# Output projection split by token block and column half, layer norm pipelined per token block, and the branch outputs spread over four PSUM banks

A Trainium2 kernel in raw Bass, reviewed for correctness before it was run.

## The reference

~~~python
import math
import jax, jax.numpy as jnp
from jax import lax
import numpy as np
D_MODEL = 1024
BATCH = 1
SEQ = 256
DEPTH = 2
SSM_WIDTH = 256
SSM_GROUP = 16
SSM_GROUPS = SSM_WIDTH // SSM_GROUP
SSM_STATE = 64
HGRN_HEADS = 4
HGRN_DK = 64
HGRN_DV = 64
HGRN_WIDTH = HGRN_HEADS * HGRN_DV
HGRN_CHUNK = 64
ATT_HEADS = 8
ATT_HEAD_DIM = 64
ATT_WIDTH = ATT_HEADS * ATT_HEAD_DIM
ATT_Q_RANK = 256
ATT_KV_RANK = 128
IDX_HEADS = 4
IDX_DIM = 64
TOPK_MAX = 256
Q_BLOCK = 128
MASK_VALUE = -1e30
N_BRANCHES = 3
FFN_DENSE = 2816
N_EXPERTS = 8
TOP_K = 2
FFN_EXPERT = 3584
N_DENSE_LAYERS = (DEPTH + 1) // 2
N_MOE_LAYERS = DEPTH // 2
DEEPNORM_ALPHA = (2 * DEPTH) ** 0.25
DEEPNORM_BETA = (8 * DEPTH) ** -0.25
LN_EPS = 1e-5
RMS_EPS = 1e-6
F_MIN = 1e-12
IN_SPLITS = (SSM_WIDTH,
             HGRN_HEADS * HGRN_DK,
             HGRN_HEADS * HGRN_DK,
             HGRN_WIDTH,
             HGRN_WIDTH,
             ATT_Q_RANK,
             ATT_KV_RANK,
             IDX_DIM,
             IDX_HEADS,
             N_BRANCHES * D_MODEL)
N_IN = sum(IN_SPLITS)
kernel_name = 'hybrid_s5_hgrn2_dsa_deepnorm_moe'
def layer_norm(x, g, b):
    xf = x.astype(jnp.float32)
    mu = jnp.mean(xf, axis=-1, keepdims=True)
    var = jnp.mean(jnp.square(xf - mu), axis=-1, keepdims=True)
    return ((xf - mu) * lax.rsqrt(var + LN_EPS) * g + b).astype(x.dtype)
def rms_norm(x, g):
    xf = x.astype(jnp.float32)
    return (xf * lax.rsqrt(jnp.mean(xf * xf, axis=-1, keepdims=True) + RMS_EPS) * g).astype(x.dtype)
def swiglu(x, wg, wu, wd):
    return (jax.nn.silu(x @ wg) * (x @ wu)) @ wd
def _ssm_combine(e1, e2):
    a1r, a1i, b1r, b1i = e1
    a2r, a2i, b2r, b2i = e2
    return (a2r * a1r - a2i * a1i,
            a2r * a1i + a2i * a1r,
            a2r * b1r - a2i * b1i + b2r,
            a2r * b1i + a2i * b1r + b2i)
def s5_branch(u, log_dt, lam_re, lam_im, b_re, b_im, c_re, c_im, d_skip, w_glu, b_glu, w_out):
    f32 = jnp.float32
    bsz, seq, _ = u.shape
    uf = u.astype(f32)
    ug = uf.reshape(bsz, seq, SSM_GROUPS, SSM_GROUP)
    lre, lim = lam_re.astype(f32), lam_im.astype(f32)
    dt = jnp.exp(log_dt.astype(f32))[:, None]
    mag = jnp.exp(lre * dt)
    ang = lim * dt
    a_re, a_im = mag * jnp.cos(ang), mag * jnp.sin(ang)
    den = lre * lre + lim * lim
    coef_re = ((a_re - 1.0) * lre + a_im * lim) / den
    coef_im = (a_im * lre - (a_re - 1.0) * lim) / den
    br, bi = b_re.astype(f32), b_im.astype(f32)
    bb_re = coef_re[..., None] * br - coef_im[..., None] * bi
    bb_im = coef_re[..., None] * bi + coef_im[..., None] * br
    bu_re = jnp.einsum('bsgc,gpc->bsgp', ug, bb_re)
    bu_im = jnp.einsum('bsgc,gpc->bsgp', ug, bb_im)
    ar = jnp.broadcast_to(a_re, bu_re.shape)
    ai = jnp.broadcast_to(a_im, bu_re.shape)
    _, _, h_re, h_im = lax.associative_scan(_ssm_combine, (ar, ai, bu_re, bu_im), axis=1)
    y = (jnp.einsum('bsgp,gcp->bsgc', h_re, c_re.astype(f32))
         - jnp.einsum('bsgp,gcp->bsgc', h_im, c_im.astype(f32)))
    y = y.reshape(bsz, seq, SSM_WIDTH) + d_skip.astype(f32) * uf
    y = jax.nn.gelu(y)
    y = y * jax.nn.sigmoid(y @ w_glu.astype(f32) + b_glu.astype(f32))
    return y.astype(u.dtype) @ w_out
def hgrn2_branch(q, f_logit, i_in, g_out, lower_bound, norm_g, w_out):
    f32 = jnp.float32
    bsz, seq, _ = q.shape
    nc = seq // HGRN_CHUNK
    def heads(t, dim):
        return jnp.moveaxis(t.astype(f32).reshape(bsz, nc, HGRN_CHUNK, HGRN_HEADS, dim), 1, 0)
    z = f_logit.astype(f32)
    lb = lower_bound.astype(f32)
    f = lb + (1.0 - lb) * jax.nn.sigmoid(z)
    log_f = jnp.log(jnp.maximum(f, F_MIN))
    k_in = (1.0 - lb) * jax.nn.sigmoid(-z)
    qh, kh, vh = heads(q, HGRN_DK), heads(k_in, HGRN_DK), heads(i_in, HGRN_DV)
    bcum = jnp.cumsum(heads(log_f, HGRN_DK), axis=2)
    causal = jnp.tril(jnp.ones((HGRN_CHUNK, HGRN_CHUNK), dtype=bool))[None, :, :, None, None]
    def step(state, inp):
        qc, kc, vc, bc = inp
        o_inter = jnp.einsum('bthk,bhkv->bthv', qc * jnp.exp(bc), state)
        diff = bc[:, :, None] - bc[:, None, :]
        decay = jnp.where(causal, jnp.exp(jnp.where(causal, diff, 0.0)), 0.0)
        att = jnp.einsum('bthk,bshk,btshk->bhts', qc, kc, decay)
        o_intra = jnp.einsum('bhts,bshv->bthv', att, vc)
        b_last = bc[:, -1]
        state = (jnp.exp(b_last)[..., None] * state
                 + jnp.einsum('bshk,bshv->bhkv', kc * jnp.exp(b_last[:, None] - bc), vc))
        return state, o_inter + o_intra
    s0 = jnp.zeros((bsz, HGRN_HEADS, HGRN_DK, HGRN_DV), f32)
    _, o = lax.scan(step, s0, (qh, kh, vh, bcum))
    o = jnp.moveaxis(o, 0, 1).reshape(bsz, seq, HGRN_HEADS, HGRN_DV)
    o = rms_norm(o, norm_g).reshape(bsz, seq, HGRN_WIDTH) * jax.nn.silu(g_out.astype(f32))
    return o.astype(q.dtype) @ w_out
def dsa_branch(c_q, c_kv, k_idx, w_idx, q_norm_g, kv_norm_g, w_uq, w_qidx, w_ukv, w_out):
    f32 = jnp.float32
    bsz, seq, _ = c_q.shape
    n_sel = min(TOPK_MAX, seq // 4)
    cq = rms_norm(c_q, q_norm_g)
    ckv = rms_norm(c_kv, kv_norm_g)
    q = (cq @ w_uq).reshape(bsz, seq, ATT_HEADS, ATT_HEAD_DIM)
    q_idx = (cq @ w_qidx).reshape(bsz, seq, IDX_HEADS, IDX_DIM)
    kv = (ckv @ w_ukv).reshape(bsz, seq, 2, ATT_HEADS, ATT_HEAD_DIM)
    k, v = kv[:, :, 0], kv[:, :, 1]
    kid = k_idx.astype(f32)
    w = w_idx.astype(f32) * IDX_HEADS ** -0.5
    slopes = 2.0 ** (-8.0 * jnp.arange(1, ATT_HEADS + 1, dtype=f32) / ATT_HEADS)
    key_pos = jnp.arange(seq)
    nb = seq // Q_BLOCK
    def blocks(t):
        return jnp.moveaxis(t.reshape(bsz, nb, Q_BLOCK, *t.shape[2:]), 1, 0)
    def attend(inp):
        qb, qib, wb, start = inp
        q_pos = start + jnp.arange(Q_BLOCK)
        s_idx = jnp.einsum('bthd,bsd->bths', qib.astype(f32), kid) * IDX_DIM ** -0.5
        score = jnp.einsum('bths,bth->bts', jax.nn.relu(s_idx), wb)
        score = jnp.where(key_pos[None, None, :] <= q_pos[None, :, None], score, MASK_VALUE)
        _, sel = lax.top_k(score, n_sel)
        valid = sel <= q_pos[None, :, None]
        k_sel = jax.vmap(lambda kk, ii: kk[ii])(k, sel)
        v_sel = jax.vmap(lambda vv, ii: vv[ii])(v, sel)
        logits = jnp.einsum('bthd,btkhd->bthk', qb.astype(f32), k_sel.astype(f32)) * ATT_HEAD_DIM ** -0.5
        dist = (q_pos[None, :, None] - sel).astype(f32)
        logits = logits - slopes[None, None, :, None] * dist[:, :, None, :]
        logits = jnp.where(valid[:, :, None, :], logits, MASK_VALUE)
        p = jax.nn.softmax(logits, axis=-1)
        return jnp.einsum('bthk,btkhd->bthd', p, v_sel.astype(f32))
    starts = jnp.arange(nb) * Q_BLOCK
    o = lax.map(attend, (blocks(q), blocks(q_idx), blocks(w), starts))
    o = jnp.moveaxis(o, 0, 1).reshape(bsz, seq, ATT_WIDTH)
    return o.astype(c_q.dtype) @ w_out
def moe_ffn(x, router, wg, wu, wd):
    bsz, seq, d = x.shape
    xt = x.reshape(bsz * seq, d)
    logits = (xt @ router).astype(jnp.float32)
    top_val, top_idx = lax.top_k(logits, TOP_K)
    top_w = jax.nn.softmax(top_val, axis=-1)
    out = jnp.zeros((bsz * seq, d), jnp.float32)
    for e in range(N_EXPERTS):
        gate_e = jnp.sum(jnp.where(top_idx == e, top_w, 0.0), axis=-1)
        out = out + gate_e[:, None] * swiglu(xt, wg[e], wu[e], wd[e])
    return out.astype(x.dtype).reshape(bsz, seq, d)
def setup_inputs(seed: int = 0) -> dict:
    key = jax.random.key(seed)
    ks = jax.random.split(key, 40)
    f32 = jnp.float32
    def nrm(i, shape, scale):
        return jax.random.normal(ks[i], shape, f32) * scale
    G, P = SSM_GROUPS, SSM_STATE
    lam_im0 = jnp.broadcast_to(jnp.pi * jnp.arange(P, dtype=f32), (DEPTH, G, P))
    return {
        'x': nrm(0, (BATCH, SEQ, D_MODEL), 1.0),
        'w_in': nrm(1, (DEPTH, D_MODEL, N_IN), D_MODEL ** -0.5),
        'ssm_log_dt': jax.random.uniform(ks[2], (DEPTH, G), f32, math.log(1e-3), math.log(1e-1)),
        'ssm_lambda_re': -0.5 + nrm(3, (DEPTH, G, P), 0.01),
        'ssm_lambda_im': lam_im0 + nrm(4, (DEPTH, G, P), 0.01),
        'ssm_b_re': nrm(5, (DEPTH, G, P, SSM_GROUP), (2 * SSM_GROUP) ** -0.5),
        'ssm_b_im': nrm(6, (DEPTH, G, P, SSM_GROUP), (2 * SSM_GROUP) ** -0.5),
        'ssm_c_re': nrm(7, (DEPTH, G, SSM_GROUP, P), (2 * P) ** -0.5),
        'ssm_c_im': nrm(8, (DEPTH, G, SSM_GROUP, P), (2 * P) ** -0.5),
        'ssm_d': nrm(9, (DEPTH, SSM_WIDTH), 1.0),
        'ssm_w_glu': nrm(10, (DEPTH, SSM_WIDTH, SSM_WIDTH), SSM_WIDTH ** -0.5),
        'ssm_b_glu': nrm(11, (DEPTH, SSM_WIDTH), 0.01),
        'ssm_w_out': nrm(12, (DEPTH, SSM_WIDTH, D_MODEL), SSM_WIDTH ** -0.5 * DEEPNORM_BETA),
        'hgrn_lb_logits': nrm(13, (DEPTH, HGRN_HEADS * HGRN_DK), 1.0),
        'hgrn_norm_g': 1.0 + nrm(14, (DEPTH, HGRN_DV), 0.01),
        'hgrn_w_out': nrm(15, (DEPTH, HGRN_WIDTH, D_MODEL), HGRN_WIDTH ** -0.5 * DEEPNORM_BETA),
        'attn_q_norm_g': 1.0 + nrm(16, (DEPTH, ATT_Q_RANK), 0.01),
        'attn_kv_norm_g': 1.0 + nrm(17, (DEPTH, ATT_KV_RANK), 0.01),
        'attn_w_uq': nrm(18, (DEPTH, ATT_Q_RANK, ATT_WIDTH), ATT_Q_RANK ** -0.5),
        'attn_w_qidx': nrm(19, (DEPTH, ATT_Q_RANK, IDX_HEADS * IDX_DIM), ATT_Q_RANK ** -0.5),
        'attn_w_ukv': nrm(20, (DEPTH, ATT_KV_RANK, 2 * ATT_WIDTH), ATT_KV_RANK ** -0.5),
        'attn_w_out': nrm(21, (DEPTH, ATT_WIDTH, D_MODEL), ATT_WIDTH ** -0.5 * DEEPNORM_BETA),
        'w_o': nrm(22, (DEPTH, D_MODEL, D_MODEL), D_MODEL ** -0.5 * DEEPNORM_BETA),
        'ln_g': 1.0 + nrm(23, (DEPTH, 2, D_MODEL), 0.01),
        'ln_b': nrm(24, (DEPTH, 2, D_MODEL), 0.01),
        'ffn_w_gate': nrm(25, (N_DENSE_LAYERS, D_MODEL, FFN_DENSE), D_MODEL ** -0.5),
        'ffn_w_up': nrm(26, (N_DENSE_LAYERS, D_MODEL, FFN_DENSE), D_MODEL ** -0.5),
        'ffn_w_down': nrm(27, (N_DENSE_LAYERS, FFN_DENSE, D_MODEL), FFN_DENSE ** -0.5 * DEEPNORM_BETA),
        'moe_router': nrm(28, (N_MOE_LAYERS, D_MODEL, N_EXPERTS), D_MODEL ** -0.5),
        'moe_w_gate': nrm(29, (N_MOE_LAYERS, N_EXPERTS, D_MODEL, FFN_EXPERT), D_MODEL ** -0.5),
        'moe_w_up': nrm(30, (N_MOE_LAYERS, N_EXPERTS, D_MODEL, FFN_EXPERT), D_MODEL ** -0.5),
        'moe_w_down': nrm(31, (N_MOE_LAYERS, N_EXPERTS, FFN_EXPERT, D_MODEL), FFN_EXPERT ** -0.5 * DEEPNORM_BETA),
    }
def reference(x, w_in, ssm_log_dt, ssm_lambda_re, ssm_lambda_im, ssm_b_re, ssm_b_im, ssm_c_re, ssm_c_im,
              ssm_d, ssm_w_glu, ssm_b_glu, ssm_w_out, hgrn_lb_logits, hgrn_norm_g, hgrn_w_out,
              attn_q_norm_g, attn_kv_norm_g, attn_w_uq, attn_w_qidx, attn_w_ukv, attn_w_out, w_o,
              ln_g, ln_b, ffn_w_gate, ffn_w_up, ffn_w_down, moe_router, moe_w_gate, moe_w_up, moe_w_down):
    bsz, seq, _ = x.shape
    split_at = np.cumsum(IN_SPLITS)[:-1].tolist()
    lb_soft = jax.nn.softmax(hgrn_lb_logits.astype(jnp.float32), axis=0)
    lower_bounds = jnp.concatenate([jnp.zeros_like(lb_soft[:1]), jnp.cumsum(lb_soft[1:], axis=0)], axis=0)
    h = x
    for l in range(DEPTH):
        proj = h @ w_in[l]
        u, hq, hf, hi, hg, cq, ckv, kidx, widx, gates = jnp.split(proj, split_at, axis=-1)
        y_ssm = s5_branch(u, ssm_log_dt[l], ssm_lambda_re[l], ssm_lambda_im[l], ssm_b_re[l], ssm_b_im[l],
                          ssm_c_re[l], ssm_c_im[l], ssm_d[l], ssm_w_glu[l], ssm_b_glu[l], ssm_w_out[l])
        y_hg = hgrn2_branch(hq, hf, hi, hg, lower_bounds[l], hgrn_norm_g[l], hgrn_w_out[l])
        y_att = dsa_branch(cq, ckv, kidx, widx, attn_q_norm_g[l], attn_kv_norm_g[l],
                           attn_w_uq[l], attn_w_qidx[l], attn_w_ukv[l], attn_w_out[l])
        g = jax.nn.sigmoid(gates.astype(jnp.float32)).reshape(bsz, seq, N_BRANCHES, D_MODEL)
        mixed = g[:, :, 0] * y_ssm + g[:, :, 1] * y_hg + g[:, :, 2] * y_att
        mix_out = mixed.astype(h.dtype) @ w_o[l]
        h = layer_norm(DEEPNORM_ALPHA * h + mix_out, ln_g[l, 0], ln_b[l, 0])
        if l % 2 == 0:
            ffn = swiglu(h, ffn_w_gate[l // 2], ffn_w_up[l // 2], ffn_w_down[l // 2])
        else:
            ffn = moe_ffn(h, moe_router[l // 2], moe_w_gate[l // 2], moe_w_up[l // 2], moe_w_down[l // 2])
        h = layer_norm(DEEPNORM_ALPHA * h + ffn, ln_g[l, 1], ln_b[l, 1])
    return h
_drawn_inputs = setup_inputs
def setup_inputs(seed=0):
    import zlib
    import numpy as np
    out = dict(_drawn_inputs(seed))
    spreads = {}
    factors = {'ssm_log_dt': 49.672,
     'ssm_lambda_re': 64.0,
     'ssm_lambda_im': 51.256,
     'ssm_b_re': 64.0,
     'ssm_b_im': 64.0,
     'ssm_c_re': 64.0,
     'ssm_c_im': 62.32,
     'ssm_w_glu': 2.738,
     'ssm_b_glu': 25.764,
     'hgrn_norm_g': 8.0,
     'attn_q_norm_g': 5.484,
     'attn_kv_norm_g': 8.0}
    for name, (base, spread) in spreads.items():
        noise = np.random.default_rng([zlib.crc32(name.encode()), seed]).standard_normal(out[name].shape)
        drawn = base * np.exp(spread * noise) if base else spread * noise
        out[name] = __import__('jax').numpy.asarray(drawn.astype(out[name].dtype))
    for name, factor in factors.items():
        out[name] = (out[name] * factor).astype(out[name].dtype)
    return out
~~~

## The kernel before

This version passed the check below.

Parts that the change does not touch are left out, as marked.

~~~python
import math
from contextlib import ExitStack
import concourse.bass as bass
from concourse import mybir
F32 = mybir.dt.float32
F32R = mybir.dt.float32r
I32 = mybir.dt.int32
U8 = mybir.dt.uint8
ALU = mybir.AluOpType
ACT = mybir.ActivationFunctionType
AX_X = mybir.AxisListType.X
P = 128
T, D, DEPTH = 256, 1024, 2
TB = T // P
KD = D // P
SSM_W, SSM_G, SSM_C, SSM_N = 256, 16, 16, 64
STILES = SSM_G * SSM_N // P
HG_H, HG_K = 4, 64
AH, AD = 8, 64
IH = 4
N_SEL = 64
MASK = -1e30
TAKEN = -3e38
FFN_D, FFN_E, NE = 2816, 3584, 8
ALPHA = (2 * DEPTH) ** 0.25
COL_Q, COL_F, COL_V, COL_G, COL_CQ, COL_KV, COL_GATE = 256, 512, 768, 1024, 1280, 1536, 1732
N_KVI = 128 + 64 + 4
SLOT = 2048
RAW, SPLIT = 6, 3
CAP = 128
MAGIC = 1.5 * 2.0 ** 23
TWO_PI = (6.28125, 0.0019350051879882812, 2 * math.pi - 6.28125 - 0.0019350051879882812)
CH_FFN = FFN_D // 256
GR_MOE = FFN_E // 512
def psum_plan():
# ... lines 36 to 40 left out
    for l in range(DEPTH):
# ... lines 42 to 65 left out
                use(3, "o", l, 0)
        use(4, "o", l, 1)
        use(6, "ho", l)
        for pr in range(4):
            use((0, 2)[pr % 2], "bu", l, pr, 0), use((1, 3)[pr % 2], "bu", l, pr, 1)
            if pr == 0:
                use(5, "gate", l, 9)
            if pr == 1:
                use(7, "oT", l, 0), use(5, "oT", l, 1)
                use(6, "gate", l, 10)
            if pr == 2:
                use(5, "hoT", l)
                use(7, "gate", l, 11)
        use(4, "ssy", l)
        for q in range(4):
            use((5, 6)[q % 2], "y", l, 1, q)
        for q in range(4):
            use((5, 6)[q % 2], "y", l, 2, q)
        use(7, "glu", l)
        for q in range(4):
            use((5, 6)[q % 2], "y", l, 0, q)
        for c in range(4):
            use(c, "wo", l, c)
        for g in range(4):
            use(4 + g, "hT", l, 0, g)
        if l == 0:
            for tb in range(TB):
                for hf in range(2):
                    use(4 + 2 * tb + hf, "fd", tb, hf)
            for c in range(CH_FFN):
                use(c % 2, "fg", c), use(2 + c % 2, "fu", c)
            for g in range(4):
                use(g, "hT", l, 1, g)
        else:
            use(0, "router"), use(1, "rank")
    seen, plan = [0] * 8, {}
# ... lines 102 to 106 left out
def hybrid_kernel(nc, x, w_in, log_dt, lam_re, lam_im, b_re, b_im, c_re, c_im, ssm_d, w_glu, b_glu, ssm_w_out,
# ... lines 108 to 111 left out
    def tiles(src, r0, k, c0, n):
        return src[r0:r0 + k * P, c0:c0 + n].rearrange("(k p) n -> p k n", p=P)
    for l in range(DEPTH):
        for name, c0, n in (("cq", COL_CQ, 256), ("kvi", COL_KV, N_KVI), ("u", 0, 256), ("hq", COL_Q, 256),
                            ("hf", COL_F, 256), ("hv", COL_V, 256), ("hg", COL_G, 256)):
# ... lines 117 to 144 left out
    N_JOBS = len(jobs)
    split_names = [n for n, _ in jobs if n[0] in ("fg", "fu", "fd")]
    split_at = {name: m for m, name in enumerate(split_names)}
    N_SPLIT = len(split_names)
# ... lines 149 to 154 left out
    N_MOE = len(moe_jobs)
# ... lines 156 to 158 left out
    with ctx:
# ... lines 160 to 172 left out
        def S(name):
            if name not in sems:
                sems[name] = ctx.enter_context(nc.semaphore(name))
            return sems[name]
        bank = [ctx.enter_context(nc.psum_tensor(f"bank{b}", [P, 512], F32))[:, :] for b in range(8)]
# ... lines 178 to 286 left out
        MS, MEAN, RMS = stat[:, 0:4], stat[:, 4:8], stat[:, 8:12]
# ... lines 288 to 295 left out
        LAYER = lambda l: l + 1
# ... lines 297 to 363 left out
        def run_pass(eng, second, start, body):
            start(Expert(second, None))
            with nc.Fori(0, NE - 1, engines=[eng.engine], hint_back_edge=True) as e:
                body(Expert(second, e))
            body(Expert(second, NE - 1, last=True))
        def moe_slot(j):
            s = (N_JOBS + j) % RAW
            return s, j // RAW
        last_use = {"uq": ("qi",), "ukv": ("v", 1), "glu": ("glu",)}
        def released(eng, n):
            name = jobs[n][0]
            if name in split_at:
                eng.wait_ge(S("lo_full"), split_at[name] + 1)
                return
            kind, l = name[:2]
            label = name
            if kind == "wout":
                label = ("y", l, name[2], 3)
            elif kind in last_use:
                label = (last_use[kind][0], l) + last_use[kind][1:]
            full(eng, *label)
        PER_SLOT = N_MOE // RAW
        block = ctx.enter_context(nc.Block())
        @block.sync
        def _(sp):
            for tb in range(TB):
                sp.dma_start(h_t[:, tb, :], x[0, tb * P:(tb + 1) * P, :]).then_inc(S("x_in"), 16)
            for n, (name, parts) in enumerate(jobs):
                if n >= RAW:
                    released(sp, n - RAW)
                for at, (k, m), src in parts:
                    dst = raw[n % RAW][:, at:at + k * m].rearrange("p (k n) -> p k n", k=k)
                    sp.dma_start(dst, src).then_inc(raw_full[n % RAW], 16)
            def load(e, it, j, ahead=0):
                kind, g, hf = moe_jobs[j]
                s, turn = moe_slot(j)
                if it is not None:
                    sp.wait_ge(S("lo_full"), it * N_MOE + (N_SPLIT + j + ahead * N_MOE - RAW + 1))
                if kind == "d":
                    src = moe_down[0, ahead:][bass.ds(e, 1)][:, 512 * g + 256 * hf:512 * g + 256 * hf + 256, :]
                else:
                    w = moe_gate if kind == "g" else moe_up
                    src = w[0, ahead:][bass.ds(e, 1)][:, 512 * hf:512 * hf + 512, 512 * g:512 * g + 512]
                src = src.rearrange("e (k p) n -> p (e k) n", p=P)
                dst = raw[s][:, :].rearrange("p (k n) -> p k n", k=src.shape[1])
                sp.dma_start(dst, src).then_inc(raw_full[s], 16)
            FIRST = moe_at["d", 0, 0]
# ... lines 411 to 430 left out
            for tb in range(TB):
                sp.wait_ge(S("h_ready"), 2 * (2 * DEPTH - 1) + tb + 1)
                sp.dma_start(out[0, tb * P:(tb + 1) * P, :], h_t[:, tb, :]).then_inc(S("stored"), 16)
            sp.wait_ge(S("stored"), 32)
        @block.gpsimd
        def _(pool):
# ... lines 437 to 493 left out
            def rotations(l):
# ... lines 495 to 498 left out
                for i in range(8):
# ... lines 500 to 505 left out
                    link(pool.tensor_tensor(t0, s0, ws, ALU.mult))
                    link(pool.tensor_tensor(c1, c1, t0, ALU.subtract))
                    pool.tensor_tensor(s1, c0, ws, ALU.mult)
                    link(pool.tensor_tensor(t0, s0, wc, ALU.mult))
                    link(pool.tensor_tensor(s1, s1, t0, ALU.add))
                    if i < 7:
                        link(pool.tensor_tensor(sc[:, 8, :], wpow[:, 1, i, :], wpow[:, 1, i, :], ALU.mult))
                        link(pool.tensor_tensor(wpow[:, 0, i + 1, :], wpow[:, 0, i, :], wpow[:, 0, i, :], ALU.mult))
                        link(pool.tensor_tensor(wpow[:, 0, i + 1, :], wpow[:, 0, i + 1, :], sc[:, 8, :], ALU.subtract))
                        link(pool.tensor_tensor(sc[:, 8, :], wpow[:, 0, i, :], wpow[:, 1, i, :], ALU.mult))
                        link(pool.tensor_scalar(wpow[:, 1, i + 1, :], sc[:, 8, :], 2.0, 0.0, ALU.mult, ALU.add))
                pool.sem_inc(S("tables"), 1)
            def load_norm(n):
                l, j = divmod(n, 2)
                if n > 0:
                    pool.wait_ge(S("h_ready"), 2 * n)
                pool.dma_start(lng[:, 0, :], ln_g[l, j:j + 1, :].to_broadcast((P, D))).then_inc(S("norm_in"), 16)
                pool.dma_start(lng[:, 1, :], ln_b[l, j:j + 1, :].to_broadcast((P, D))).then_inc(S("norm_in"), 16)
            def rsqrt(dst, src, tmp, scale, eps):
                link(pool.tensor_scalar(tmp, src, scale, eps, ALU.mult, ALU.add))
                return pool.tensor_tensor(dst, tmp, pow_m[:, 0:1].to_broadcast(tuple(dst.shape)), ALU.pow)
            def norm(n):
                pool.wait_ge(S("norm_var"), n + 1)
                rsqrt(rstd, mv[:, :, 1], veps, 1.0, 1e-5).then_inc(S("norm_rstd"), 1)
            tables(0)
            for l in range(DEPTH):
                L = LAYER(l)
                if l > 0:
                    pool.wait_ge(S("h_ready"), 4 * l)
                for ri, src in enumerate((b_re, b_im)):
                    pool.dma_start(b_raw[:, ri], src[l].rearrange("(j g) p c -> (g p) j c", g=2)).then_inc(S("bc_in"), 16)
                for ri, src in enumerate((c_re, c_im)):
                    pool.dma_start(c_raw[:, ri], src[l].rearrange("(m g) c p -> (g c) m p", m=2)).then_inc(S("bc_in"), 16)
                cols = [(0, ssm_d[l]), (2, b_glu[l]), (4, q_norm_g[l])]
                for c, src in cols:
                    pool.dma_start(scol[:, c:c + 2], src.rearrange("(m p) -> p m", p=P), allow_slow_non_contiguous=True).then_inc(S("col_in"), 16)
                pool.dma_start(scol[:, 6:7], kv_norm_g[l].rearrange("(m p) -> p m", p=P), allow_slow_non_contiguous=True).then_inc(S("col_in"), 16)
                for i in range(2):
                    pool.dma_start(lbl[:, i, :], lb_logits[i].rearrange("(m p) -> p m", p=P), allow_slow_non_contiguous=True).then_inc(S("col_in"), 16)
                pool.dma_start(hgn, hg_norm_g[l:l + 1, :].to_broadcast((P, HG_K))).then_inc(S("col_in"), 16)
                load_norm(2 * l)
                if l == DEPTH - 1:
                    pool.dma_start(wrt, router[0].rearrange("(k p) e -> p k e", p=P)).then_inc(S("router_in"), 16)
                pool.memset(b_exp, 0.0)
# ... lines 550 to 556 left out
                cim = wide(sc[:, 14, :], (P, STILES, SSM_C))
                for ri, (w0, w1, op) in enumerate(((cre, cim, ALU.subtract), (cim, cre, ALU.add))):
                    pool.tensor_tensor(b_tmp[:, 0], b_raw[:, 0], w0, ALU.mult)
                    link(pool.tensor_tensor(b_tmp[:, 1], b_raw[:, 1], w1, ALU.mult))
# ... lines 561 to 578 left out
                pool.wait_ge(S("ho_sum"), L)
                rsqrt(hrr, hss, hss, 1.0 / HG_K, 1e-6).then_inc(S("ho_rms"), 1)
                for pr in range(4):
                    ct, st = pair(cos_t, pr), pair(sin_t, pr)
# ... lines 583 to 589 left out
                    pool.tensor_tensor(sp_[1], gi, ct, ALU.mult).then_inc(S("scan_used"), 1)
                    pool.tensor_tensor(hre, hre, sp_[0], ALU.subtract).then_inc(S("states"), 1)
                    pool.wait_ge(S("scan_used"), 4 * l + pr + 1)
                    pool.tensor_tensor(him, him, sp_[1], ALU.add).then_inc(S("states"), 1)
# ... lines 594 to 603 left out
                if l == 0:
                    pool.wait_ge(S("h_ready"), 2)
                    load_norm(1)
                    tables(1)
# ... lines 608 to 617 left out
        def _(act):
            link = Link(act, "act_link")
            def evac(dst, label, part=None, last=True, func=ACT.Copy, scale=1.0, bias=0.0):
                src = full(act, *label)
                src = src if part is None else part(src)
# ... lines 623 to 634 left out
            def hi(name):
# ... lines 636 to 639 left out
                act.activation(whi[m % SPLIT], raw[n % RAW], ACT.Copy).then_inc(S("hi_full"), 1)
            def hi_e(x, kind, g, half, ahead=0):
                j = moe_at[kind, g, half] + ahead * N_MOE
                s, turn = moe_slot(j)
# ... lines 644 to 650 left out
            for l in range(DEPTH):
                L = LAYER(l)
# ... lines 653 to 750 left out
                else:
# ... lines 752 to 755 left out
                    for tb in range(TB):
                        act.activation(ht_h[:, tb, :], h_t[:, tb, :], ACT.Copy).then_inc(S("ht_h"), 1)
                    act.wait_ge(S("top_diff"), 1)
                    act.activation(rs[:, 6, :], rs[:, 5, :], ACT.Exp).then_inc(S("top_exp"), 1)
# ... lines 760 to 797 left out
        def _(pe):
            owed = []
            def mm(dst, lhs, rhs, start, stop):
                ins = pe.matmul(dst, lhs, rhs, start=start, stop=stop)
                if owed:
                    ins.then_inc(S("split_free"), 1)
                    owed.clear()
                return ins
            def bank_for(*label):
                b, n = plan[label]
                if n > 0:
                    pe.wait_ge(bank_free[b], n)
                return bank[b]
            def done(ins, *label):
                ins.then_inc(bank_full[plan[label][0]], 1)
            def chunk(name):
                n = job_at[name]
                pe.wait_ge(raw_full[n % RAW], full_value[n])
                return raw[n % RAW]
            def by_token(name, label, n, lhs, ready=None):
                w = chunk(name)[:, 0:KD * n].rearrange("p (k n) -> p k n", k=KD)
                b = bank_for(*label)
                for tb in range(TB):
                    for k in range(KD):
                        if ready and tb == 0:
                            ready(k)
                        ins = mm(b[:, 256 * tb:256 * tb + n], lhs[:, k, tb * P:(tb + 1) * P], w[:, k, :],
                                 k == 0, k == KD - 1)
                done(ins, *label)
            def by_column(name, label):
                w = chunk(name).rearrange("p (k n) -> p k n", k=KD)
                b = bank_for(*label)
                for m in range(2):
                    for k in range(KD):
                        ins = mm(b[:, 256 * m:256 * m + 256], w[:, k, m * P:(m + 1) * P], hT[:, k, :],
                                 k == 0, k == KD - 1)
                done(ins, *label)
            def transposes(label, sources):
                b = bank_for(*label)
                for i, src in enumerate(sources):
                    ins = pe.transpose(b[0:src.shape[1], i * P:(i + 1) * P], src, ident)
                done(ins, *label)
            pe.wait_ge(S("consts"), 4)
            pe.wait_ge(S("x_in"), 32)
            for g in range(4):
                tb, kk = divmod(g, 2)
                transposes(("xT", g), [h_t[:, tb, P * k:P * (k + 1)] for k in range(4 * kk, 4 * kk + 4)])
            for l in range(DEPTH):
                L = LAYER(l)
# ... lines 847 to 990 left out
                def y_out(br, src, names, quarters=range(4)):
                    w = [chunk(n).rearrange("p (k n) -> p k n", k=2) for n in names]
                    nk = 2 * len(names)
                    for q in quarters:
                        b = bank_for("y", l, br, q)
                        for m in range(2):
                            for k in range(nk):
                                ins = mm(b[:, 256 * m:256 * m + 256],
                                         w[k // 2][:, k % 2, P * (2 * q + m):P * (2 * q + m + 1)], src[:, k, :],
                                         k == 0, k == nk - 1)
                        done(ins, "y", l, br, q)
                taken(pe, "hoT", l)
                y_out(1, hoT, [("wout", l, 1)])
                ssm_out(2)
                taken(pe, "oT", l, 1)
                y_out(2, oT, [("wout", l, 2, 0), ("wout", l, 2, 1)], (0, 1))
                ssm_out(3)
                y_out(2, oT, [("wout", l, 2, 0), ("wout", l, 2, 1)], (2, 3))
                pe.wait_ge(S("gelu"), L)
                w = chunk(("glu", l))[:, 0:512].rearrange("p (k n) -> p k n", k=2)
                b = bank_for("glu", l)
                for m in range(2):
                    for k in range(2):
                        ins = mm(b[:, 256 * m:256 * m + 256], w[:, k, P * m:P * m + P], yg[:, k, :], k == 0, k == 1)
                done(ins, "glu", l)
                pe.wait_ge(S("ssm_out"), L)
                y_out(0, ys, [("wout", l, 0)])
                def mixed_ready(k):
                    if k % 2 == 0:
                        pe.wait_ge(S("mixed"), 4 * l + k // 2 + 1)
                for c in range(4):
                    by_token(("wo", l, c), ("wo", l, c), 256, gates, mixed_ready if c == 0 else None)
                for g in range(4):
                    tb, kk = divmod(g, 2)
                    pe.wait_ge(S("h_ready"), 4 * l + tb + 1)
                    transposes(("hT", l, 0, g), [h_t[:, tb, P * k:P * (k + 1)] for k in range(4 * kk, 4 * kk + 4)])
                if l == 0:
                    for g in range(4):
                        taken(pe, "hT", 0, 0, g)
                    def split_chunk(name):
                        m = split_at[name]
                        pe.wait_ge(S("lo_full"), m + 1)
                        return whi[m % SPLIT], wlo[m % SPLIT]
                    def up(kind, c):
                        wh, wl = (w.rearrange("p (k n) -> p k n", k=KD) for w in split_chunk((kind, c)))
                        b = bank_for(kind, c)
                        for m in range(2):
                            for k in range(KD):
                                dst, cs = b[:, 256 * m:256 * m + 256], slice(m * P, (m + 1) * P)
                                mm(dst, wh[:, k, cs], xh[:, k, :], k == 0, False)
                                mm(dst, wh[:, k, cs], xl[:, k, :], False, False)
                                ins = mm(dst, wl[:, k, cs], xh[:, k, :], False, k == KD - 1)
                        done(ins, kind, c)
                        owed.append(1)
                    def down(c):
                        pe.wait_ge(S("ffn_al"), c + 1)
                        wh, wl = (w.rearrange("p (k n) -> p k n", k=2) for w in split_chunk(("fd", c)))
                        for tb in range(TB):
                            for hf in range(2):
                                b = bank_for("fd", tb, hf) if c == 0 else bank[4 + 2 * tb + hf]
                                for k in range(2):
                                    ts, ds = slice(tb * P, (tb + 1) * P), slice(512 * hf, 512 * hf + 512)
# ... lines 1053 to 1064 left out
                    for g in range(4):
                        tb, kk = divmod(g, 2)
                        pe.wait_ge(S("h_ready"), 2 + tb + 1)
                        transposes(("hT", 0, 1, g), [h_t[:, tb, P * k:P * (k + 1)] for k in range(4 * kk, 4 * kk + 4)])
                    owed.clear()
# ... lines 1070 to 1091 left out
            def done_e(x, ins, *label):
                ins.then_inc(bank_full[x.at(*label)[0]], 1)
            def halves(x, kind, g, half, ahead=0):
                j = moe_at[kind, g, half] + ahead * N_MOE
                pe.wait_ge(S("lo_full"), x.it * N_MOE + (N_SPLIT + j + 1))
                m = (N_SPLIT + j) % SPLIT
                return whi[m], wlo[m]
            def gather(x, sel_made):
                pe.wait_ge(S("sel"), sel_made)
                for i in range(4):
# ... lines 1102 to 1107 left out
                    done_e(x, ins, "xe", i)
            def up_half(x, kind, g, half, b, ahead=0):
                wh, wl = (w.rearrange("p (k n) -> p k n", k=4) for w in halves(x, kind, g, half, ahead))
                for k in range(4):
# ... lines 1112 to 1116 left out
                return ins
            def up_e(x, kind, g):
                b = room_e(x, kind, g)
                up_half(x, kind, g, 0, b)
# ... lines 1121 to 1185 left out
        def _(dve):
# ... lines 1187 to 1192 left out
            link(dve.tensor_copy(lev, ip))
            link(dve.tensor_scalar(lev_mask[:, 0, :], lev, 0.0, None, ALU.is_equal))
            link(dve.tensor_tensor(lev, lev, cmp_, ALU.mult))
            for j in range(7):
                link(dve.tensor_scalar(below, lev, float(2 << j), None, ALU.is_lt))
                link(dve.scalar_tensor_tensor(lev_mask[:, j + 1, :], lev, float(1 << j), below, ALU.is_ge, ALU.mult))
            link(dve.tensor_scalar(par_i, par_i, 4, 1, ALU.logical_shift_right, ALU.bitwise_and))
# ... lines 1200 to 1202 left out
            link(dve.memset(scol[:, 9:11], 1.0))
            def taken_by(b_label, ins):
                ins.then_inc(bank_free[plan[b_label][0]], 1)
                taken(dve, *b_label)
            def lo(name):
                n, m = job_at[name], split_at[name]
                dve.wait_ge(S("hi_full"), m + 1)
                dve.tensor_tensor(wlo[m % SPLIT], raw[n % RAW], whi[m % SPLIT].bitcast(F32), ALU.subtract
                                  ).then_inc(S("lo_full"), 1)
            def lo_e(x, kind, g, half, ahead=0):
                j = moe_at[kind, g, half] + ahead * N_MOE
                m, (s, _) = (N_SPLIT + j) % SPLIT, moe_slot(j)
                dve.wait_ge(S("hi_full"), x.it * N_MOE + (N_SPLIT + j + 1))
                dve.tensor_tensor(wlo[m], raw[s], whi[m].bitcast(F32), ALU.subtract).then_inc(S("lo_full"), 1)
            def norm_stats(tb, hf):
                link(dve.bn_stats(bn6[:, tb, hf, :], h_t[:, tb, 512 * hf:512 * hf + 512]))
            def layer_norm(n):
                for tb in range(TB):
                    ins = dve.bn_aggr(mv[:, tb, :], bn6[:, tb])
                ins.then_inc(S("norm_var"), 1)
                dve.wait_ge(S("norm_in"), 32 * (n + 1))
                dve.wait_ge(S("norm_var"), n + 1)
                for tb in range(TB):
                    link(dve.scalar_tensor_tensor(h_t[:, tb, :], h_t[:, tb, :], mv[:, tb, 0:1], lng[:, 0, :],
                                                  ALU.subtract, ALU.mult))
                    if tb == 0:
                        dve.wait_ge(S("norm_rstd"), n + 1)
                    dve.scalar_tensor_tensor(h_t[:, tb, :], h_t[:, tb, :], rstd[:, tb:tb + 1], lng[:, 1, :],
                                             ALU.mult, ALU.add).then_inc(S("h_ready"), 1)
            def flat(ap):
                return ap.rearrange("p a t -> p (a t)")
            for l in range(DEPTH):
                L = LAYER(l)
                dve.wait_ge(S("rms"), L)
                dve.wait_ge(S("kid"), L)
                cqb, kvb = by(256)(full(dve, "cq", l)), by(256)(full(dve, "kvi", l))
                for tb in range(TB):
                    ins = dve.tensor_scalar(cqs[:, tb, 0:256], cqb[:, tb, :], RMS[:, tb:tb + 1], None, ALU.mult)
                ins.then_inc(bank_free[plan[("cq", l)][0]], 1)
                for tb in range(TB):
                    ins = dve.tensor_scalar(cqs[:, tb, 256:384], kvb[:, tb, 0:128], RMS[:, 2 + tb:3 + tb], None, ALU.mult)
                ins.then_inc(bank_free[plan[("kvi", l)][0]], 1)
                if l > 0:
                    dve.wait_ge(S("col_in"), 112 * L)
                    dve.tensor_tensor(lbl[:, 1, :], lbl[:, 1, :], lbl[:, 0, :], ALU.subtract).then_inc(S("lb_diff"), 1)
                    dve.wait_ge(S("lb_sig"), 1)
                    link(dve.tensor_scalar(scol[:, 9:11], scol[:, 7:9], -1.0, 1.0, ALU.mult, ALU.add))
                taken(dve, "hf", l)
                for m in range(2):
                    link(dve.tensor_scalar(hP[:, m, :], hP[:, m, :], scol[:, 9 + m:10 + m], scol[:, 7 + m:8 + m],
                                           ALU.mult, ALU.add))
                    link(dve.tensor_scalar(hk[:, m, :], hk[:, m, :], scol[:, 9 + m:10 + m], None, ALU.mult))
                link(dve.tensor_scalar(hP, hP, 1e-12, None, ALU.max))
                taken(dve, "hq", l)
                dve.memset(hR, 1.0).then_inc(S("lev_qk"), 1)
                dve.wait_ge(S("hg_sig"), L)
                ins = dve.tensor_tensor(hgs, hgs, by(256)(full(dve, "hg", l)), ALU.mult)
                taken_by(("hg", l), ins)
                dve.wait_ge(S("col_in"), 112 * L)
                hgs8 = hgs.rearrange("p b (h k) -> p (b h) k", k=HG_K)
# ... lines 1263 to 1286 left out
                for tb in range(TB):
# ... lines 1288 to 1298 left out
                    link(dve.tensor_reduce(mx, probs[tb], AX_X, ALU.max))
                    dve.tensor_scalar(mx, mx, -1.0, None, ALU.mult).then_inc(S("row_max"), 1)
                dve.wait_ge(S("lev_zero"), 2 * L)
                dve.wait_ge(S("h_att_zero"), L)
# ... lines 1303 to 1348 left out
                for pr in range(4):
# ... lines 1350 to 1356 left out
                    link(dve.tensor_tensor(gr, sv[0], sv[1], ALU.add))
                    taken_by(("bu", l, pr, 1), dve.tensor_tensor(sv[0], bi, ct, ALU.mult))
                    taken_by(("bu", l, pr, 0), dve.tensor_tensor(sv[1], br, st, ALU.mult))
                    link(dve.tensor_tensor(gi, sv[0], sv[1], ALU.subtract))
                    for g in (gr, gi):
                        for i in range(2):
# ... lines 1363 to 1365 left out
                def mix(br, q):
                    g0 = gates[:, 8 * br + 2 * q:8 * br + 2 * q + 2, :]
                    ins = dve.tensor_tensor(g0, g0, by(256)(full(dve, "y", l, br, q)), ALU.mult)
                    taken_by(("y", l, br, q), ins)
                    return g0
                taken(dve, "gate", l, 11)
                for q in range(4):
                    mix(1, q)
                for q in range(4):
                    if q == 2:
                        b = full(dve, "ssy", l)
                        for m in range(2):
                            ins = dve.scalar_tensor_tensor(ys[:, m, :], uT[:, m, :], scol[:, m:m + 1],
                                                           b[:, 256 * m:256 * m + 256], ALU.mult, ALU.add)
                        ins.then_inc(bank_free[plan[("ssy", l)][0]], 1)
                    g2 = mix(2, q)
                    g1 = gates[:, 8 + 2 * q:8 + 2 * q + 2, :]
                    link(dve.tensor_tensor(g1, g1, g2, ALU.add))
                for q in range(4):
                    g0 = mix(0, q)
                    dve.tensor_tensor(g0, g0, gates[:, 8 + 2 * q:8 + 2 * q + 2, :], ALU.add).then_inc(S("mixed"), 1)
                for c in range(4):
                    hs = h_t[:, :, 256 * c:256 * c + 256]
                    ins = dve.scalar_tensor_tensor(hs, hs, ALPHA, by(256)(full(dve, "wo", l, c)), ALU.mult, ALU.add)
                    taken_by(("wo", l, c), ins)
                    if c == 1:
                        lo(("fg", 0)) if l == 0 else lo_e(Expert(0, None), "g", 0, 0)
                    if c % 2 == 1:
                        norm_stats(0, c // 2), norm_stats(1, c // 2)
                layer_norm(2 * l)
                if l == 0:
                    for g in range(4):
                        tb, kk = divmod(g, 2)
                        dve.wait_ge(S("xh"), g + 1)
                        part = lambda ap: ap[:, 4 * kk:4 * kk + 4, tb * P:(tb + 1) * P]
                        ins = dve.tensor_tensor(part(xl), by(P)(full(dve, "hT", 0, 0, g)), part(xh).bitcast(F32), ALU.subtract)
                        ins.then_inc(bank_free[plan[("hT", 0, 0, g)][0]], 1)
                    lo(("fu", 0))
                    for c in range(CH_FFN):
                        if c + 1 < CH_FFN:
                            lo(("fg", c + 1)), lo(("fu", c + 1))
                        taken(dve, "fg", c)
                        af = flat(a_f[c % 2])
                        ins = dve.tensor_tensor(af, af, full(dve, "fu", c)[:, :], ALU.mult)
                        taken_by(("fu", c), ins)
                        lo(("fd", c))
                        dve.wait_ge(S("ffn_ah"), c + 1)
                        dve.tensor_tensor(a_l[c % 2], a_f[c % 2], a_h[c % 2].bitcast(F32), ALU.subtract
                                          ).then_inc(S("ffn_al"), 1)
                    for tb in range(TB):
                        for hf in range(2):
                            hs = h_t[:, tb, 512 * hf:512 * hf + 512]
                            ins = dve.scalar_tensor_tensor(hs, hs, ALPHA, full(dve, "fd", tb, hf)[:, :], ALU.mult, ALU.add)
                            taken_by(("fd", tb, hf), ins)
                            norm_stats(tb, hf)
                    layer_norm(1)
            lo_e(Expert(0, None), "g", 0, 1), lo_e(Expert(0, None), "u", 0, 0)
            for g in range(4):
                taken(dve, "hT", 1, 0, g)
            for tb in range(TB):
                dve.wait_ge(S("ht_h"), tb + 1)
                dve.tensor_tensor(ht_l[:, tb, :], h_t[:, tb, :], ht_h[:, tb, :].bitcast(F32), ALU.subtract
                                  ).then_inc(S("ht_l"), 1)
            lgt, oh1, oh2, tmp, msk, rank, gat = (rt[:, i] for i in range(7))
            r8 = over
            link(dve.tensor_scalar(r8, jrow[:, 0:NE], -1.0, float(NE), ALU.mult, ALU.add))
            r8b = r8.unsqueeze(1).to_broadcast((P, TB, NE))
            b = full(dve, "router")
            ins = dve.tensor_copy(lgt, b[:, 0:TB * NE].rearrange("p (b e) -> p b e", e=NE))
            taken_by(("router",), ins)
            src = lgt
            for oh, m in ((oh1, 0), (oh2, 2)):
# ... lines 1438 to 1442 left out
                if m == 0:
                    link(dve.scalar_tensor_tensor(msk, oh, TAKEN, lgt, ALU.mult, ALU.add))
                    src = msk
            dve.tensor_tensor(rs[:, 5, :], rs[:, 2, :], rs[:, 0, :], ALU.subtract).then_inc(S("top_diff"), 1)
            dve.tensor_tensor(msk, oh1, oh2, ALU.add).then_inc(S("routed"), 1)
            dve.wait_ge(S("top_exp"), 1)
            link(dve.tensor_scalar(rs[:, 7, :], rs[:, 6, :], 1.0, None, ALU.add))
            link(dve.reciprocal(rs[:, 7, :], rs[:, 7, :]))
            link(dve.tensor_tensor(rs[:, 8, :], rs[:, 6, :], rs[:, 7, :], ALU.mult))
# ... lines 1452 to 1475 left out
            SEL_LINKS = 6
# ... lines 1477 to 1485 left out
            def expert(x):
                order = Link(dve, "dve_loop", start=x.it * SEL_LINKS)
                lo_e(x, "u", 0, 1)
                for g in range(GR_MOE):
# ... lines 1490 to 1497 left out
                    dve.wait_ge(S("et_h"), x.it * GR_MOE + (g + 1))
                    done_e(x, dve.tensor_tensor(et_l[g % 2], by(P)(x_t), et_h[g % 2].bitcast(F32), ALU.subtract), "t", g)
                    if more:
                        lo_e(x, "d", g, 0), lo_e(x, "d", g, 1)
# ... lines 1502 to 1505 left out
                if not x.last:
                    gathered(x)
                    for kind, half in (("g", 0), ("g", 1), ("u", 0)):
                        lo_e(x, kind, 0, half, ahead=1)
                for q in range(4):
                    tb, hf = divmod(q, 2)
                    hs = h_t[:, tb, 512 * hf:512 * hf + 512]
                    done_e(x, dve.tensor_tensor(hs, hs, x.full(dve, "sc", q)[:, :], ALU.add), "sc", q)
                assert order.n == SEL_LINKS
                if x.last:
                    x.taken(dve, "sc", 3)
            select_expert(link), select_places(link)
            dve.wait_ge(S("h_scaled"), TB)
            run_pass(dve, 0, pass_start, expert)
            dve.wait_ge(S("over_ready"), 1)
            with dve.If(dve.value_load(over_i[0:1, 0:1], min_val=0, max_val=T) > CAP):
                again = Link(dve, "dve_again")
                again(dve.tensor_scalar(rank, rank, -float(CAP), None, ALU.add))
                again(dve.memset(cur[:, 0:1], 0.0))
                select_expert(again), select_places(again)
                run_pass(dve, 1, pass_start, expert)
            for tb in range(TB):
                norm_stats(tb, 0), norm_stats(tb, 1)
            layer_norm(2 * DEPTH - 1)
_INS = ['x', 'w_in', 'ssm_log_dt', 'ssm_lambda_re', 'ssm_lambda_im', 'ssm_b_re', 'ssm_b_im', 'ssm_c_re', 'ssm_c_im',
        'ssm_d', 'ssm_w_glu', 'ssm_b_glu', 'ssm_w_out', 'hgrn_lb_logits', 'hgrn_norm_g', 'hgrn_w_out',
        'attn_q_norm_g', 'attn_kv_norm_g', 'attn_w_uq', 'attn_w_qidx', 'attn_w_ukv', 'attn_w_out', 'w_o',
        'ln_g', 'ln_b', 'ffn_w_gate', 'ffn_w_up', 'ffn_w_down', 'moe_router', 'moe_w_gate', 'moe_w_up', 'moe_w_down']
def kernel(**inputs):
    import numpy as _np
    import concourse.bacc as _bacc
    from concourse import mybir as _mybir
    from concourse.bass_utils import run_bass_kernel_spmd as _run
    nc = _bacc.Bacc("TRN2", target_bir_lowering=False, num_devices=1)
    arrays, args = {}, []
    for name in _INS:
        a = _np.ascontiguousarray(inputs[name])
        arrays[f"in_{name}_dram"] = a
        args.append(nc.dram_tensor(f"in_{name}_dram", a.shape, _mybir.dt.from_np(a.dtype), kind="ExternalInput").ap())
    args.append(nc.dram_tensor("out_0_dram", (1, T, D), F32, kind="ExternalOutput").ap())
# ... lines 1546 to 1549 left out
~~~

## The change

The change lets the first token block finish its layer norm while the second block is still being accumulated. The output projection now fills one bank per pair of column half and token block, and the mean, variance, reciprocal root and scaling of the norm are handed between VectorE and GpSimd one token block at a time. The branch output products rotate over banks 5, 6, 0 and 1 instead of two banks, so TensorE waits less for the gating multiplies. The weight loader's release rule for the output projection follows the new order of use.

~~~diff
--- before.py
+++ after.py
@@ -77,14 +77,14 @@
                 use(5, "hoT", l)
                 use(7, "gate", l, 11)
         use(4, "ssy", l)
         for q in range(4):
-            use((5, 6)[q % 2], "y", l, 1, q)
+            use((5, 6, 0, 1)[q], "y", l, 1, q)
         for q in range(4):
-            use((5, 6)[q % 2], "y", l, 2, q)
+            use((5, 6, 0, 1)[q], "y", l, 2, q)
         use(7, "glu", l)
         for q in range(4):
-            use((5, 6)[q % 2], "y", l, 0, q)
+            use((5, 6, 0, 1)[q], "y", l, 0, q)
         for c in range(4):
             use(c, "wo", l, c)
         for g in range(4):
             use(4 + g, "hT", l, 0, g)
@@ -378,8 +378,10 @@
             kind, l = name[:2]
             label = name
             if kind == "wout":
                 label = ("y", l, name[2], 3)
+            elif kind == "wo":
+                label = ("wo", l, name[2] | 1)
             elif kind in last_use:
                 label = (last_use[kind][0], l) + last_use[kind][1:]
             full(eng, *label)
         PER_SLOT = N_MOE // RAW
@@ -524,10 +526,11 @@
             def rsqrt(dst, src, tmp, scale, eps):
                 link(pool.tensor_scalar(tmp, src, scale, eps, ALU.mult, ALU.add))
                 return pool.tensor_tensor(dst, tmp, pow_m[:, 0:1].to_broadcast(tuple(dst.shape)), ALU.pow)
             def norm(n):
-                pool.wait_ge(S("norm_var"), n + 1)
-                rsqrt(rstd, mv[:, :, 1], veps, 1.0, 1e-5).then_inc(S("norm_rstd"), 1)
+                for tb in range(TB):
+                    pool.wait_ge(S("norm_var"), TB * n + tb + 1)
+                    rsqrt(rstd[:, tb:tb + 1], mv[:, tb, 1:2], veps[:, tb:tb + 1], 1.0, 1e-5).then_inc(S("norm_rstd"), 1)
             tables(0)
             for l in range(DEPTH):
                 L = LAYER(l)
                 if l > 0:
@@ -813,15 +816,13 @@
             def chunk(name):
                 n = job_at[name]
                 pe.wait_ge(raw_full[n % RAW], full_value[n])
                 return raw[n % RAW]
-            def by_token(name, label, n, lhs, ready=None):
+            def by_token(name, label, n, lhs):
                 w = chunk(name)[:, 0:KD * n].rearrange("p (k n) -> p k n", k=KD)
                 b = bank_for(*label)
                 for tb in range(TB):
                     for k in range(KD):
-                        if ready and tb == 0:
-                            ready(k)
                         ins = mm(b[:, 256 * tb:256 * tb + n], lhs[:, k, tb * P:(tb + 1) * P], w[:, k, :],
                                  k == 0, k == KD - 1)
                 done(ins, *label)
             def by_column(name, label):
@@ -1017,10 +1018,19 @@
                 y_out(0, ys, [("wout", l, 0)])
                 def mixed_ready(k):
                     if k % 2 == 0:
                         pe.wait_ge(S("mixed"), 4 * l + k // 2 + 1)
-                for c in range(4):
-                    by_token(("wo", l, c), ("wo", l, c), 256, gates, mixed_ready if c == 0 else None)
+                for i in range(4):
+                    pr, tb = divmod(i, 2)
+                    b = bank_for("wo", l, i)
+                    for c in range(2):
+                        w = chunk(("wo", l, 2 * pr + c)).rearrange("p (k n) -> p k n", k=KD)
+                        for k in range(KD):
+                            if i == 0 and c == 0:
+                                mixed_ready(k)
+                            ins = mm(b[:, 256 * c:256 * c + 256], gates[:, k, tb * P:(tb + 1) * P], w[:, k, :],
+                                     k == 0, k == KD - 1)
+                    done(ins, "wo", l, i)
                 for g in range(4):
                     tb, kk = divmod(g, 2)
                     pe.wait_ge(S("h_ready"), 4 * l + tb + 1)
                     transposes(("hT", l, 0, g), [h_t[:, tb, P * k:P * (k + 1)] for k in range(4 * kk, 4 * kk + 4)])
@@ -1215,21 +1225,17 @@
                 dve.wait_ge(S("hi_full"), x.it * N_MOE + (N_SPLIT + j + 1))
                 dve.tensor_tensor(wlo[m], raw[s], whi[m].bitcast(F32), ALU.subtract).then_inc(S("lo_full"), 1)
             def norm_stats(tb, hf):
                 link(dve.bn_stats(bn6[:, tb, hf, :], h_t[:, tb, 512 * hf:512 * hf + 512]))
-            def layer_norm(n):
-                for tb in range(TB):
-                    ins = dve.bn_aggr(mv[:, tb, :], bn6[:, tb])
-                ins.then_inc(S("norm_var"), 1)
+            def layer_norm(n, tb):
+                dve.bn_aggr(mv[:, tb, :], bn6[:, tb]).then_inc(S("norm_var"), 1)
                 dve.wait_ge(S("norm_in"), 32 * (n + 1))
-                dve.wait_ge(S("norm_var"), n + 1)
-                for tb in range(TB):
-                    link(dve.scalar_tensor_tensor(h_t[:, tb, :], h_t[:, tb, :], mv[:, tb, 0:1], lng[:, 0, :],
-                                                  ALU.subtract, ALU.mult))
-                    if tb == 0:
-                        dve.wait_ge(S("norm_rstd"), n + 1)
-                    dve.scalar_tensor_tensor(h_t[:, tb, :], h_t[:, tb, :], rstd[:, tb:tb + 1], lng[:, 1, :],
-                                             ALU.mult, ALU.add).then_inc(S("h_ready"), 1)
+                dve.wait_ge(S("norm_var"), TB * n + tb + 1)
+                link(dve.scalar_tensor_tensor(h_t[:, tb, :], h_t[:, tb, :], mv[:, tb, 0:1], lng[:, 0, :],
+                                              ALU.subtract, ALU.mult))
+                dve.wait_ge(S("norm_rstd"), TB * n + tb + 1)
+                dve.scalar_tensor_tensor(h_t[:, tb, :], h_t[:, tb, :], rstd[:, tb:tb + 1], lng[:, 1, :],
+                                         ALU.mult, ALU.add).then_inc(S("h_ready"), 1)
             def flat(ap):
                 return ap.rearrange("p a t -> p (a t)")
             for l in range(DEPTH):
                 L = LAYER(l)
@@ -1383,17 +1389,18 @@
                     link(dve.tensor_tensor(g1, g1, g2, ALU.add))
                 for q in range(4):
                     g0 = mix(0, q)
                     dve.tensor_tensor(g0, g0, gates[:, 8 + 2 * q:8 + 2 * q + 2, :], ALU.add).then_inc(S("mixed"), 1)
-                for c in range(4):
-                    hs = h_t[:, :, 256 * c:256 * c + 256]
-                    ins = dve.scalar_tensor_tensor(hs, hs, ALPHA, by(256)(full(dve, "wo", l, c)), ALU.mult, ALU.add)
-                    taken_by(("wo", l, c), ins)
-                    if c == 1:
+                for i in range(4):
+                    pr, tb = divmod(i, 2)
+                    hs = h_t[:, tb, 512 * pr:512 * pr + 512]
+                    ins = dve.scalar_tensor_tensor(hs, hs, ALPHA, full(dve, "wo", l, i)[:, :], ALU.mult, ALU.add)
+                    taken_by(("wo", l, i), ins)
+                    norm_stats(tb, pr)
+                    if i == 1:
                         lo(("fg", 0)) if l == 0 else lo_e(Expert(0, None), "g", 0, 0)
-                    if c % 2 == 1:
-                        norm_stats(0, c // 2), norm_stats(1, c // 2)
-                layer_norm(2 * l)
+                    if pr == 1:
+                        layer_norm(2 * l, tb)
                 if l == 0:
                     for g in range(4):
                         tb, kk = divmod(g, 2)
                         dve.wait_ge(S("xh"), g + 1)
@@ -1417,9 +1424,9 @@
                             hs = h_t[:, tb, 512 * hf:512 * hf + 512]
                             ins = dve.scalar_tensor_tensor(hs, hs, ALPHA, full(dve, "fd", tb, hf)[:, :], ALU.mult, ALU.add)
                             taken_by(("fd", tb, hf), ins)
                             norm_stats(tb, hf)
-                    layer_norm(1)
+                        layer_norm(1, tb)
             lo_e(Expert(0, None), "g", 0, 1), lo_e(Expert(0, None), "u", 0, 0)
             for g in range(4):
                 taken(dve, "hT", 1, 0, g)
             for tb in range(TB):
@@ -1525,9 +1532,9 @@
                 select_expert(again), select_places(again)
                 run_pass(dve, 1, pass_start, expert)
             for tb in range(TB):
                 norm_stats(tb, 0), norm_stats(tb, 1)
-            layer_norm(2 * DEPTH - 1)
+                layer_norm(2 * DEPTH - 1, tb)
 _INS = ['x', 'w_in', 'ssm_log_dt', 'ssm_lambda_re', 'ssm_lambda_im', 'ssm_b_re', 'ssm_b_im', 'ssm_c_re', 'ssm_c_im',
         'ssm_d', 'ssm_w_glu', 'ssm_b_glu', 'ssm_w_out', 'hgrn_lb_logits', 'hgrn_norm_g', 'hgrn_w_out',
         'attn_q_norm_g', 'attn_kv_norm_g', 'attn_w_uq', 'attn_w_qidx', 'attn_w_ukv', 'attn_w_out', 'w_o',
         'ln_g', 'ln_b', 'ffn_w_gate', 'ffn_w_up', 'ffn_w_down', 'moe_router', 'moe_w_gate', 'moe_w_up', 'moe_w_down']
~~~

## The check

The check is the build for the chip, then a run in the instruction-level simulator with its race detector on. The run must end, and the outputs must be finite and agree with the reference within bounds. The ways it can end:

A. it passes
B. a data race: two accesses to the same memory (SBUF, PSUM or DRAM) that nothing orders, a PSUM bank conflict among them
C. a semaphore race: a wait that different increments can meet, or an increment or clear that is not ordered with a wait and can change what the wait sees
D. deadlock or hang: instructions wait on each other for ever, whether the build finds the cycle, the simulator stops, or the run times out
E. NaN or inf turns up in an output or on the way
F. wrong values: finite, but they differ from the reference by more than the check allows
G. a read of memory that was never written or still holds another tile's data, or an access out of bounds
H. the build refuses the kernel: no space, an operand or instruction that the hardware rules do not allow, or a check of the builder such as low-precision accumulation
I. the chip stops the program with an error

## The review, before the run

**Output-projection weights and slot reuse.** This is where the new order could go wrong. Chunk `c` used to be finished after one bank. Now it is read for `i = 2*pr` and again for `i = 2*pr + 1`, with `pr = c // 2`. The last reader is therefore `i = c | 1`: chunks 0 and 1 end at 1, chunks 2 and 3 at 3. `label = ("wo", l, name[2] | 1)` says exactly that, so no slot is overwritten before the second token block has read it. Two chunks must be resident together, and six slots allow it. The later release needs only TensorE to reach `i = 1` or `i = 3`. Those products wait for the `mixed` counts and for freed banks, and nothing loaded later.

**Output-projection layout.** Bank `i` holds columns `256*c` for `c` in 0 and 1, for tokens of block `tb`. VectorE adds the whole bank into `h_t[:, tb, 512*pr:512*pr + 512]`, which matches. The two accumulation groups in a bank run one after the other, so the second `start` clears no open sum. `mixed_ready` covers all eight `k` during `i == 0, c == 0`, and the rest follows in program order.

**Banks 0 and 1 for the branch outputs.** The plan for bank 0 is `bu` pair 0, `bu` pair 2, `y` 1/2/0 at `q = 2`, then `wo` 0. TensorE issues `y_out(1)`, `y_out(2)`, `y_out(0)`, then `wo`, the same order. The `bu` banks are freed by VectorE after their last read. VectorE finishes its pair loop before any `mix`, so the new wait is looser than the old one on `mix(1, 0)`. `wo` 0 and 1 now wait for `mix(0, 2)` and `mix(0, 3)`, and VectorE reaches both without needing `wo`. The split of branch 2 around `ssm_out(3)` closes no cycle: quarters 2 and 3 need only `mix(1, 2)` and `mix(1, 3)`, issued before the wait for `ssy`. `wout` is still released at quarter 3, now on bank 1.

**Norm semaphores.** `norm_var` gets one increment per block, so norm `n` spans `2n+1` to `2n+2`. GpSimd and VectorE both wait for `TB * n + tb + 1`. `norm_rstd` has the same numbering. Over four norms the totals are 8 and 8. `h_ready` still rises by two per norm, so `load_norm` at `2 * n`, the transposes at `4 * l + tb + 1` and the final store at `2 * (2 * DEPTH - 1) + tb + 1` remain right.

**Norm buffers.**
- `bn6` is linked before `bn_aggr` reads it.
- `mv[:, tb]` is fenced by the own-engine `norm_var` wait, and against GpSimd by `norm_rstd`.
- `rstd` and `veps` use separate columns per block.
- GpSimd rewrites `rstd` for the next norm only after `load_norm` has waited for `h_ready`.
- `lng` is replaced only after both blocks are done.

**Early wait inside the evacuation loops.** VectorE now waits for GpSimd before evacuating `wo` 3, and before the second block of `fd`. The visible GpSimd work ahead of these norms needs neither evacuation. `lo(("fg", 0))` still follows the second evacuation. Its load should depend on a job before the `wo` chunks, if the elided job list runs in order of use.

**Same-engine hazards on `h_t`.** `taken_by` waits for the evacuation before `norm_stats` reads it. Blocks 0 and 1 occupy disjoint bytes, so TensorE may transpose block 0 while VectorE updates block 1.

**Numerics.** Sums keep their order over `k`, and the statistics use the same 512-wide pieces.

**Least trust.** Elided code could still pass `ready` to `by_token`, or wait on the old `norm_var` or `wo` meaning. The `tb == 0` test in the removed hook fitted only the mixed operand, which argues against another caller.

Chances: A 89%, B 3%, C 1%, D 3%, E 0.5%, F 1%, G 0.5%, H 1.5%, I 0.5%.

Forecast: A

## The result

The version passed the check.

## Which parts matter

Each of these was run through the same check:

- the change without its part at lines 81 to 86 (from `use((5, 6)[q % 2], "y", l, 1, q)`) of the kernel before: passed the check
- the change without its part at lines 382 to 529 (from `elif kind in last_use:`) of the kernel before: failed with a data race ("RaceCondition: Single-core race (core 0) / WRITE(raw2_51) without proper synchronization with prior op READ(raw2_51) which is PE instruction #635, but this WRITE is only synchronized with PE instructions through #634. The current op is SDMA packets on HWDGE queue of SP (qSPDynamicHW) engines 0,1,2,3,4,5,6,7,8,9,10,11,12,13,14,15 (#35 on engine 0). / Prior Instruction I-4066 :  PE Matmult wait:S[raw_full2]>=96 out=[dt.float32@bank1_set:[[512, 128], [1, 256]]] in=[dt.float32@raw2_51_set:[[2048, 128], [1, 256]], dt.float32@gates_82_set+128:[[6144, 128], [1,")

## Why

**Slot release for the output projection.** This is the place that the runs decide. Each `wo` chunk is now read twice: trip `i` reads chunks `2 * pr` and `2 * pr + 1` with `pr, tb = divmod(i, 2)`. Chunks 0 and 1 are read by trips 0 and 1, chunks 2 and 3 by trips 2 and 3. The last reader of chunk `c` is trip `c | 1`, which is what `label = ("wo", l, name[2] | 1)` waits for.

Under the old rule the label was the name itself. Chunk 1 would wait for bank 1 and chunk 3 for bank 3, which is still right. Chunk 0 would be released after trip 0 and chunk 2 after trip 2, each one trip early.

The run without the part from `elif kind in last_use:` failed just there. Its message names a DMA write to `raw2_51` against PE instruction #635, synchronized only through #634. That matmul writes the first 256 columns of `bank1` and reads `gates` at +128. In the new code this is trip `i = 1`, `c = 0`, `k = 0`: the first matmul of the second token block, and chunk 0. #634 fits the last matmul of trip 0, whose `done` the old label waited for. The low number points to layer 0: by the plan, that layer's 22 `up` calls alone put 22 × 48 matmuls ahead of layer 1, more than 635.

**The GpSimd norm.** The same part also holds the new `norm`, so that run took both back and stopped at the slot race. It does not test the norm.

By the code, VectorE waits for `TB * n + tb + 1` on `norm_rstd`, and GpSimd now gives one increment per block. The old form gave one per norm and read both blocks of `mv` after `norm_var` reached `n + 1`. With the new VectorE side it would read block 1 before that block's `bn_aggr`, and the wait for a second increment would have no timely source (not run).

As written, four norms give eight increments on each semaphore and every wait on them that is printed fits. The columns of `rstd`, `veps` and `mv` are separate per block.

**The affine rows.** `h_ready` still rises by two per norm, so `pool.wait_ge(S("h_ready"), 2 * n)` holds back the next load of `lng` until both blocks are done. The waits for `h_ready` at 2 before `load_norm(1)` and at `4 * l` at the head of layer 1 ask for the same; if those too counted only one block, the load could overwrite rows in use (not run).

**Banks.** The change without its part from `use((5, 6)[q % 2], "y", l, 1, q)` passed too. The four-bank spread is therefore not needed for correctness. With it, the plan lists bank 0 as `bu`, three uses by `y` at `q = 2`, then `wo` 0, which is the order in which TensorE asks for it. Each reuse waits in `bank_for` for VectorE's `taken_by`.

**Output projection values.** Bank `i` holds 512 columns of one token block, and VectorE adds it into `h_t[:, tb, 512*pr:512*pr + 512]`. The two accumulations in a bank follow one another, so the second start destroys no open sum. Swapping `pr` and `tb` on VectorE only would give wrong values (not run).

**Not settled.** No run isolates the norm handshake, the new `wo` loop or the per-block placement of `layer_norm`. Some definitions and call sites are left out, and the pass covers them only as a whole.

## On a chip

A simulator pass says nothing measured about the time the overlap saves, nor about how the engines' real timing falls. The Trainium skill's PSUM page says the chip does not arbitrate two engines on one bank and quadrant but reports a collision, so safety there rests on waits such as those on `bank_full` and `bank_free`. No chip run is shown.

## The review in hindsight

The forecast was right. The deciding step was the first one: "The last reader is therefore `i = c | 1`: chunks 0 and 1 end at 1, chunks 2 and 3 at 3." The run without that rule failed with a race on exactly such a chunk, at the first matmul of the second trip. The bank reasoning also held, and the run with the old rotation shows that either plan passes the check.

One step stayed open. For the earlier wait on GpSimd the review leaned on "visible GpSimd work" and on an elided job list, and said so. The passing run settles that for the whole, without showing each link. No real flaw stands out.

## What to carry to other kernels

When a loop nest is reordered so that one loaded buffer serves more than one trip, find the new last reader of every buffer and change the release to that trip. The old release may remain right for some buffers (here chunks 1 and 3) and be one trip early for the others, so check each index. When a handshake is split from one increment per round into one per block, renumber both sides and every wait on the old count, and check that the buffers behind it are separate per block.
